# A change to a kernel

A Trainium2 kernel in Tile. Each change is traced through the code before it is run; then its result is given, and at the end why.

## The inputs

From the reference program:

~~~python
D_MODEL = 1024
BATCH = 1
SEQ = 1024
DEPTH = 1
ATTN_WIDTH = D_MODEL // 2
SSM_WIDTH = D_MODEL - ATTN_WIDTH
HEAD_DIM = 64
N_Q_HEADS = ATTN_WIDTH // HEAD_DIM
N_KV_HEADS = 2
Q_PER_KV = N_Q_HEADS // N_KV_HEADS
KV_WIDTH = N_KV_HEADS * HEAD_DIM
WINDOW = 128
BLOCK = 128
SSM_GROUP = 16
N_SSM_GROUPS = SSM_WIDTH // SSM_GROUP
STATE = 64
D_FF = 4 * D_MODEL
IN_WIDTH = ATTN_WIDTH + 2 * KV_WIDTH + SSM_WIDTH
N_MOD = 6
EPS = 1e-6
NEG_INF = -1e30
DT_MIN = 1e-3
DT_MAX = 1e-1
kernel_name = "hymba_swa_s5_sqrelu_adaln"
_drawn_inputs = setup_inputs
def setup_inputs(seed: int = 0) -> dict:
    key = jax.random.key(seed)
    ks = jax.random.split(key, 32)
    f32 = jnp.float32
    def nrm(k, shape, scale):
        return jax.random.normal(k, shape, f32) * scale
    def gain(k, shape):
        return 1.0 + 0.05 * jax.random.normal(k, shape, f32)
    L, G, P, C = DEPTH, N_SSM_GROUPS, STATE, SSM_GROUP
    n_idx = jnp.arange(P, dtype=f32)[None, None, :]
    return {
        "x": nrm(ks[0], (BATCH, SEQ, D_MODEL), 1.0),
        "c": nrm(ks[1], (BATCH, D_MODEL), 1.0),
        "w_ada": nrm(ks[2], (L, D_MODEL, N_MOD * D_MODEL), 0.5 * D_MODEL ** -0.5),
        "b_ada": nrm(ks[3], (L, N_MOD * D_MODEL), 0.02),
        "pre_mix_g": gain(ks[4], (L, D_MODEL)),
        "w_in": nrm(ks[5], (L, D_MODEL, IN_WIDTH), D_MODEL ** -0.5),
        "attn_sinks": nrm(ks[6], (L, N_Q_HEADS), 0.5),
        "lam_re": -0.5 * jnp.exp(0.05 * jax.random.normal(ks[7], (L, G, P), f32)),
        "lam_im": math.pi * n_idx + 0.01 * jax.random.normal(ks[8], (L, G, P), f32),
        "log_dt": jax.random.uniform(ks[9], (L, G), f32, math.log(DT_MIN), math.log(DT_MAX)),
        "b_re": nrm(ks[10], (L, G, P, C), (2.0 * C) ** -0.5),
        "b_im": nrm(ks[11], (L, G, P, C), (2.0 * C) ** -0.5),
        "c_re": nrm(ks[12], (L, G, C, P), (2.0 * P) ** -0.5 * 4.0),
        "c_im": nrm(ks[13], (L, G, C, P), (2.0 * P) ** -0.5 * 4.0),
        "d_skip": nrm(ks[14], (L, SSM_WIDTH), 1.0),
        "w_glu": nrm(ks[15], (L, SSM_WIDTH, SSM_WIDTH), SSM_WIDTH ** -0.5),
        "b_glu": nrm(ks[16], (L, SSM_WIDTH), 0.02),
        "attn_out_g": gain(ks[17], (L, ATTN_WIDTH)),
        "ssm_out_g": gain(ks[18], (L, SSM_WIDTH)),
        "w_out": nrm(ks[19], (L, D_MODEL, D_MODEL), D_MODEL ** -0.5),
        "post_mix_g": gain(ks[20], (L, D_MODEL)),
        "pre_mlp_g": gain(ks[21], (L, D_MODEL)),
        "w_mlp_in": nrm(ks[22], (L, D_MODEL, D_FF), D_MODEL ** -0.5),
        "w_mlp_out": nrm(ks[23], (L, D_FF, D_MODEL), D_FF ** -0.5),
        "post_mlp_g": gain(ks[24], (L, D_MODEL)),
    }
def setup_inputs(seed=0):
    import zlib
    import numpy as np
    out = dict(_drawn_inputs(seed))
    spreads = {}
    factors = {'pre_mix_g': 3.466,
     'attn_sinks': 3.321,
     'lam_re': 8.0,
     'b_glu': 8.0,
     'attn_out_g': 5.806,
     'ssm_out_g': 5.423,
     'post_mix_g': 3.548,
     'pre_mlp_g': 3.499,
     'post_mlp_g': 4.282}
    for name, (base, spread) in spreads.items():
        noise = np.random.default_rng([zlib.crc32(name.encode()), seed]).standard_normal(out[name].shape)
        drawn = base * np.exp(spread * noise) if base else spread * noise
        out[name] = __import__('jax').numpy.asarray(drawn.astype(out[name].dtype))
    for name, factor in factors.items():
        out[name] = (out[name] * factor).astype(out[name].dtype)
    return out
~~~

## The kernel

This version passes the check below. Parts that the changes do not touch are left out, as marked.

~~~python
import math
from contextlib import ExitStack
import concourse.bass as bass
import concourse.tile as tile
from concourse import mybir
from concourse._compat import with_exitstack
from concourse.masks import make_identity
F32 = mybir.dt.float32
F32R = mybir.dt.float32r
BF16 = mybir.dt.bfloat16
AF = mybir.ActivationFunctionType
ALU = mybir.AluOpType
AX = mybir.AxisListType
P = 128
D = 1024
S = 1024
NT = 8
KC = 8
FF = 4096
NF = FF // P
G = 32
CI = 16
NST = 64
W = 512
EPS = 1e-6
BIG = 1e31
SLOPES = [2.0 ** (-(h + 1)) for h in range(8)]
@with_exitstack
def tile_hymba(ctx: ExitStack, tc: tile.TileContext, x, c, w_ada, b_ada, pre_mix_g, w_in,
# ... lines 30 to 33 left out
    V, A, PL, T, SY = nc.vector, nc.scalar, nc.gpsimd, nc.tensor, nc.sync
# ... lines 35 to 38 left out
    cp = ctx.enter_context(tc.tile_pool(name="const", bufs=1))
    sp = ctx.enter_context(tc.tile_pool(name="slots", bufs=1))
    pp = ctx.enter_context(tc.tile_pool(name="psum", bufs=1, space=bass.MemoryType.PSUM))
    dp = ctx.enter_context(tc.tile_pool(name="dram", bufs=1, space=bass.MemoryType.DRAM))
    cnt = [0]
    def nm(s):
        cnt[0] += 1
        return f"{s}_{cnt[0]}"
    def ct(shape, dt, name):
        return cp.tile(shape, dt, tag=name, name=nm(name))
    def slot(tag, shape, dt, name):
        return sp.tile(shape, dt, tag=tag, name=nm(name))
    NBANK = {"A": 4, "B": 2, "C": 1, "D": 1}
    def ps(tag, name="ps"):
        return pp.tile([P, 512], F32, tag=tag, name=nm(name), bufs=NBANK[tag])
    rot = [0]
    def psR(tags, name="pr"):
        rot[0] += 1
        return ps(tags[rot[0] % len(tags)], name)
    def bc(ap, axis, n):
        a = ap.unsqueeze(axis)
        sh = list(a.shape)
        sh[axis] = n
        return a.broadcast_to(sh)
    def f32(ap):
        return ap.bitcast(F32)
    def mm3(ps, lh, ll, rh, rl, first, last):
        T.matmul(ps, lh, rh, start=first, stop=False)
        T.matmul(ps, lh, rl, start=False, stop=False)
        T.matmul(ps, ll, rh, start=False, stop=last)
    def tt(e, o, a, b, op):
        e.tensor_tensor(o, a, b, op=op)
    MUL, ADD, SUB = ALU.mult, ALU.add, ALU.subtract
# ... lines 72 to 74 left out
    ident = ct([P, P], F32, "ident")
# ... lines 76 to 84 left out
    def small_loads():
        vrow = S5[:, 3840:3968]
        A.dma_start(vrow[0:8], pre_mlp_g.rearrange("o (r f) -> (o r) f", f=P))
        A.dma_start(vrow[8:12], b_glu.rearrange("o (r f) -> (o r) f", f=P))
        for kv in range(2):
            A.dma_start(vrow[12:16, kv * 64:kv * 64 + 64],
                        attn_out_g[0].rearrange("(k i d) -> k i d", k=2, i=4)[kv])
        A.dma_start(vrow[16:20], ssm_out_g.rearrange("o (r f) -> (o r) f", f=P))
        A.dma_start(dsk, d_skip[0].rearrange("(g c) -> g c", c=CI))
        A.dma_start(snk, attn_sinks[0].partition_broadcast(P))
# ... lines 95 to 97 left out
    ad = {}
    def pin(ins):
        tc.keep_in_program_order(ins)
    def load_x(j):
        pin(SY.dma_start(xn[j // 4][:, j % 4, :], x[j]))
    def load_k(k):
        ad[k] = []
        for q in range(2):
            a = slot((("S0", "S1"), ("S2", "S3"), ("S6", "G2S"))[k % 3][q], [P, 4, 2, P], F32, "ad")
            for s in range(2):
                pin(SY.dma_start(a[:, :, s, :], w_ada_k[:, 4 * q:4 * q + 4, s, k, :]))
            ad[k].append(a)
    def load_wu(k):
        pin(SY.dma_start(wur[:, k % 2], w_in[k * P:(k + 1) * P, 768:1280]))
# ... lines 112 to 118 left out
    ones = ct([P, P], F32, "ones")
# ... lines 120 to 131 left out
    vps = ps("D")
# ... lines 133 to 135 left out
    A.activation(cact, cT, AF.Tanh, scale=0.5)
    V.tensor_scalar(cact, cact, 0.5, 0.5, op0=MUL, op1=ADD)
# ... lines 138 to 146 left out
    def ada_parts(srcs):
        n = 1
        for d in srcs[0].shape[1:]:
            n *= d
        ap_ = ps("D", "ada")
        for q in range(KC):
            c0 = 32 * (q % 4)
            T.matmul(ap_[c0:c0 + 32, 0:n], cact32[:, q], srcs[q], start=q < 4, stop=q >= 4)
        n_ada[0] += 1
        o = parts_ada[:, n_ada[0] % 2, 0:n]
        A.activation(o, ap_[:, 0:n], AF.Copy)
        return o, ap_[:, 2 * P:2 * P + n]
# ... lines 159 to 164 left out
    def rsqrt(o, i):
        PL.tensor_scalar(o, i, EPS, None, op0=ADD)
        tt(PL, o, o, nhalf[:, 0:1], ALU.pow)
# ... lines 168 to 170 left out
    def params0():
# ... lines 172 to 179 left out
        MAGIC = 12582912.0
# ... lines 181 to 240 left out
    def norm_x(j):
        t = xn[j // 4][:, j % 4, :]
        A.activation(junk, t, AF.Square, scale=1.0 / 32.0, accum_out=ms[:, j:j + 1])
        rsqrt(rr[:, j:j + 1], ms[:, j:j + 1])
        if j != 2:
            V.tensor_scalar(t, t, rr[:, j:j + 1], None, op0=MUL)
        else:
            A.activation(t, t, AF.Copy, scale=rr[:, j:j + 1])
    def w_split(k):
        wr = wur[:, k % 2]
        A.activation(wuh[:, k, :], wr, AF.Copy)
        tt(PL, wul[:, k, :], wr, f32(wuh[:, k, :]), SUB)
# ... lines 253 to 261 left out
    def c_loads():
        for h in range(2):
            src = (c_re, c_im)[h][0]
            pin(SY.dma_start(craw[:, :, 64 * h:64 * h + 64], src.rearrange("(q g) c n -> (g c) q n", q=4)))
# ... lines 266 to 282 left out
    def b_loads():
        for h in range(2):
            src = (b_re, b_im)[h][0]
            pin(SY.dma_start(braw[64 * h:64 * h + 64, 0], src.rearrange("g p c -> p g c")))
# ... lines 287 to 299 left out
    def vecs2():
        small_loads()
        vps = ps("C", "vps")
        T.transpose(vps[:, 0:20], S5[0:20, 3840:3968], ident[0:20, 0:20])
        V.tensor_copy(vt[:, 64:84], vps[:, 0:20])
    Ft = slot("B6", [P, G, P], F32, "F")
    def f_group(qg):
        gs = slice(4 * qg, 4 * qg + 4)
        eq = S5[:, 3072:3584].rearrange("p (g s c) -> p g s c", g=4, s=8)
# ... lines 309 to 316 left out
        for g in range(4):
            T.transpose(fps[:, g * P:(g + 1) * P], eq[:, g].rearrange("p s c -> p (s c)"), ident)
        A.activation(Ft[:, gs].rearrange("p g n -> p (g n)"), fps, AF.Copy)
    G1 = ct([P, KC], F32, "G1")
    sh1 = ct([P, KC], F32, "sh1")
# ... lines 322 to 325 left out
    def u_step(j, k):
        if k == 0:
            ups[j] = ps("A", "u")
        h, o = j // 4, (j % 4) * P
        mm3(ups[j], hh[h][:, k, o:o + P], hl[h][:, k, o:o + P], wuh[:, k, :], wul[:, k, :],
            k == 0, k == KC - 1)
    def h_step(k, h):
        tp = ps("B", "xt")
        for jj in range(4):
            T.transpose(tp[:, jj * P:(jj + 1) * P], xn[h][:, jj, k * P:(k + 1) * P], ident)
        full = hf[:, k % 2]
        A.activation(full, tp, AF.Identity, scale=G1[:, k:k + 1], bias=sh1[:, k:k + 1])
        A.activation(hh[h][:, k, :], full, AF.Copy)
        tt(V, hl[h][:, k, :], full, f32(hh[h][:, k, :]), SUB)
    load_k(1)
    load_k(2)
    for k in range(KC):
# ... lines 343 to 355 left out
        for e in range(2):
            T.matmul(aps[:, e:e + 1], part[:, e * P:(e + 1) * P], sel[:, 0:1], start=True, stop=True)
        V.tensor_scalar(sh1[:, k:k + 1], aps[:, 0:1], bT[:, k:k + 1], None, op0=ADD)
        V.scalar_tensor_tensor(G1[:, k:k + 1], aps[:, 1:2], bsc[:, 0, k:k + 1], g_mix[:, k:k + 1],
                               op0=ADD, op1=MUL)
# ... lines 361 to 377 left out
    w_ada_v = w_ada.rearrange("(k p) n -> k p n", p=P)
    def ada_acc(s, acc, raws):
        for q in range(KC):
            ab = slot(raws[q % len(raws)], [P, D], F32, "adm")
            pin(SY.dma_start(ab, w_ada_v[q, :, s * D:(s + 1) * D]))
            if q == 0:
                V.tensor_scalar(acc, ab, cact[:, 0:1], None, op0=MUL)
            else:
                V.scalar_tensor_tensor(acc, ab, cact[:, q:q + 1], acc, op0=MUL, op1=ADD)
            yield
    def mods2():
        for s in (3, 4):
            acc = slot("G1S", [P, D], F32, "macc")
            yield from ada_acc(s, acc, ("S3", "S6", "S7"))
            mp = ps("D", "mp")
            for k in range(KC):
                T.matmul(mp[:, k:k + 1], acc[:, k * P:(k + 1) * P], ones[:, 0:1], start=True, stop=True)
            if s == 3:
                tt(V, sh2, mp[:, 0:KC], bT[:, 24:32], ADD)
            else:
                tt(V, G2, mp[:, 0:KC], bsc[:, 1], ADD)
                tt(V, G2, G2, g_mlp, MUL)
            yield
    gd5 = dp.tile([P, D], F32, name="gate5")
    g1 = {}
    def gates():
        for s, gain in ((5, post_mlp_g), (2, post_mix_g)):
            acc = slot("G1S", [P, D], F32, "macc")
            yield from ada_acc(s, acc, ("S3", "S7"))
            brow = slot("S3", [1, D], F32, "brow")
            pin(SY.dma_start(brow, b_ada[:, s * D:(s + 1) * D]))
            tt(V, acc[0:1], acc[0:1], brow, ADD)
            gb = slot("S7", [P, D], F32, "gb")
            pin(SY.dma_start(gb, gain[0].partition_broadcast(P)))
            yield
            g = acc if s == 2 else gb
            for h in range(2):
                gp = ps("D", "gp")
                sl = slice(h * 512, h * 512 + 512)
                T.matmul(gp, ones, acc[:, sl], start=True, stop=True)
                tt(V, g[:, sl], gp, gb[:, sl], MUL)
            if s == 5:
                SY.dma_start(gd5, g)
            else:
                g1[0] = g
            yield
    bg = mods2()
    def bg_steps(n):
        for _ in range(n):
            next(bg, None)
    for k in range(KC):
        h_step(k, 1)
        if k % 2 == 0:
            f_group(4 + k // 2)
        bg_steps(2)
    usb = slot("B8", [P, G, 8, CI], F32, "usb")
    for j in range(8):
        if j >= 4:
            for k in range(KC):
                u_step(j, k)
            bg_steps(1)
        A.activation(usb[:, :, 7 - j, :], ups[j].rearrange("p (g c) -> p g c", g=G), AF.Copy)
    U = slot("B9", [P, G, P], F32, "U")
    for qg in range(8):
        tp = psR("AABABAC", "ut")
        for g in range(4):
            T.transpose(tp[:, g * P:(g + 1) * P], usb[:, 4 * qg + g].rearrange("p s c -> p (s c)"), ident)
        A.activation(U[:, 4 * qg:4 * qg + 4].rearrange("p g n -> p (g n)"), tp, AF.Copy)
    cs = slot("G2S", [P, 2, G, 16], F32, "cs")
    R = slot("JK", [P, 512], F32, "R")
    V.tensor_copy(cs[:, 0, :, 0], par[:, 4])
    V.tensor_copy(cs[:, 1, :, 0], par[:, 5])
    m = 1
    while m < 16:
# ... lines 452 to 462 left out
        m *= 2
    V.tensor_scalar(cs[:, 1], cs[:, 1], sgn[:, 0:1], None, op0=MUL)
    tt(V, Bt, cs[:, :, :, 15], bc(rho, 1, 2), MUL)
    Rv = R.rearrange("p (g d) -> p g d", g=G)
# ... lines 467 to 471 left out
    def cs4(v, gs):
        return cs[:, v, gs].unsqueeze(2).broadcast_to([P, 4, 8, 16])
    def gCd(t):
        return t.rearrange("p (g C d) -> p g C d", g=4, C=8)
    for qg in range(8):
        vp, vs = [psR("AABABAC", "vp") for _ in range(2)]
        for g in range(4):
            gg = 4 * qg + g
            for c0, c1, src in ((0, P, 128 * gg - 1),) if gg else ((0, 1, 0), (1, P, 0)):
                rhs = Uf[:, src:src + c1 - c0]
                cols = slice(g * P + c0, g * P + c1)
                T.matmul(vp[:, cols], Ft[:, gg, :], rhs, start=True, stop=True)
                T.matmul(vs[0:64, cols], Ft[:, gg, 64:128], rhs, start=True, stop=True)
                T.matmul(vs[64:128, cols], Ft[:, gg, 0:64], rhs, start=True, stop=True)
        gs = slice(4 * qg, 4 * qg + 4)
        o = Vs[:, :, gs].rearrange("p C g d -> p g C d")
        t = gCd(m2[:, qg % 2])
        tt(V, o, gCd(vp), cs4(0, gs), MUL)
        tt(V, t, gCd(vs), cs4(1, gs), MUL)
# ... lines 491 to 495 left out
    kT = slot("S4", [P, 8, P], F32, "kT")
    vT = slot("S6", [P, 8, P], F32, "vT")
    def scan():
        k1, k2 = m2[:, 0, 0:G], m2[:, 0, G:2 * G]
        for C in range(8):
            if C:
                y, x0 = Vs[:, C - 1, :, 15], Vs[:, C, :, 0]
                tt(V, k1, y, Bt[:, 0], MUL)
                tt(V, k2[0:64], y[64:128], Bt[64:128, 1], MUL)
                tt(V, k2[64:128], y[0:64], Bt[0:64, 1], MUL)
                tt(V, x0, x0, k1, ADD)
                tt(V, x0, x0, k2, ADD)
            blk = Vs[:, C].rearrange("p g d -> p (g d)")
            V.tensor_tensor_scan(blk, R, blk, 0.0, op0=MUL, op1=ADD)
    def tables():
        cst = S5[:, 0:1024].rearrange("p (v g c) -> p v g c", v=2, g=G)
        cps = ps("C", "cps")
        for q in range(4):
            T.transpose(cps[:, q * P:(q + 1) * P], craw[:, q, :], ident)
        V.tensor_scalar(cst[:, 0].rearrange("p g c -> p (g c)"), cps, sgn[:, 0:1], None, op0=MUL)
        A.activation(cst[0:64, 1], cst[64:128, 0], AF.Copy)
        A.activation(cst[64:128, 1], cst[0:64, 0], AF.Copy, scale=-1.0)
        Gs = slot("B6", [P, G, 8, CI], F32, "Gs")
        for qg in range(4):
            tg = S5[:, 3072:3968].rearrange("p (g s c) -> p g s c", g=8, s=7)
            gs = slice(8 * qg, 8 * qg + 8)
            shp = [P, 8, 7, CI]
            pwr = pw[:, 0, 0:7, gs].rearrange("p s g -> p g s").unsqueeze(3).broadcast_to(shp)
            pwi = pw[:, 1, 0:7, gs].rearrange("p s g -> p g s").unsqueeze(3).broadcast_to(shp)
            A.activation(Gs[:, gs, 0], cst[:, 0, gs], AF.Copy)
            tt(V, Gs[:, gs, 1:8], bc(cst[:, 0, gs], 2, 7), pwr, MUL)
            tt(V, tg, bc(cst[:, 1, gs], 2, 7), pwi, MUL)
            tt(V, Gs[:, gs, 1:8], Gs[:, gs, 1:8], tg, ADD)
        Kt = slot("B8", [CI, G, P], F32, "K")
        for b in range(2):
            kp = psR("CB", "kp")
            for r in range(4):
                for q in range(4):
                    gg = 16 * b + 4 * r + q
                    T.matmul(kp[32 * q:32 * q + CI, r * P:(r + 1) * P], bb[:, 0, gg],
                             Gs[:, gg].rearrange("p s c -> p (s c)"), start=True, stop=True)
            for q in range(4):
                A.activation(Kt[:, 16 * b + q:16 * b + 16:4], kp[32 * q:32 * q + CI].rearrange("p (r n) -> p r n", r=4),
                             AF.Copy)
        dps = psR("CB", "dps")
        T.transpose(dps[0:CI, 0:G], dsk, ident[0:G, 0:G])
        dsT = ct([CI, G], F32, "dsT")
        V.tensor_copy(dsT, dps[0:CI, 0:G])
        kd = S5[0:CI, 1536:2048].rearrange("p (g c) -> p g c", g=G)
        tt(V, kd, bc(ident[0:CI, 0:CI], 1, G), bc(dsT, 2, CI), MUL)
        tt(V, Kt[:, :, 0:CI], Kt[:, :, 0:CI], kd, ADD)
        Tt = slot("B7", [P, G, P], F32, "T")
        A.activation(Tt, bc(ident, 1, G), AF.Copy, scale=0.0)
        for s in range(8):
            j = 7 - s
# ... lines 551 to 553 left out
    for m in [4, 5, 0, 1, 2, 3]:
        wr = slot("S0", [P, KC, P], F32, "wr")
        ws = []
        for kh in range(2):
            k4 = slice(4 * kh, 4 * kh + 4)
            if m < 4:
                for kv in range(2):
                    SY.dma_start(wr[:, k4, kv * 64:kv * 64 + 64], w_in_q[:, k4, kv, m, :])
            else:
                SY.dma_start(wr[:, k4, :], w_in_k[:, k4, m - 4, :])
            w_ = slot(("S1", "S2")[kh], [P, 2, 4, P], F32R, "wqk")
            A.activation(w_[:, 0], wr[:, k4], AF.Copy)
            tt(V, w_[:, 1], wr[:, k4], f32(w_[:, 0]), SUB)
            ws.append(w_)
        dst = (qT[:, m] if m < 4 else (kT, vT)[m - 4])
        pq = [ps("A", "pq") for _ in range(2)]
        for k in range(KC):
            w_ = ws[k // 4]
            for h in range(2):
                mm3(pq[h], w_[:, 0, k % 4], w_[:, 1, k % 4], hh[h][:, k, :], hl[h][:, k, :], k == 0, k == KC - 1)
        for h in range(2):
            o = dst.rearrange("p n (j l) -> p j n l", j=8)[:, 4 * h:4 * h + 4]
            A.activation(o, pq[h].rearrange("p (j n l) -> p j n l", j=4, n=8), AF.Copy,
                         scale=0.125 if m < 4 else 1.0)
        if m == 4:
            scan()
        elif m == 5:
            Gs, Tt = tables()
        else:
            bg_steps(6)
    bg_steps(99)
    z = slot("B8", [P, 8, W], F32, "z")
    Gw = slot("S7", [P, 2, 4, P], F32, "Gw")
    m3 = slot("S3", [P, 2, 512], F32, "m3")
    for qg in range(8):
        gs = slice(4 * qg, 4 * qg + 4)
        gw = Gw[:, qg % 2]
        SY.dma_start(gw[0:64], Gs[64:128, gs].rearrange("p g s c -> p g (s c)"))
        SY.dma_start(gw[64:128], Gs[0:64, gs].rearrange("p g s c -> p g (s c)"))
        y = Vs[:, :, gs].rearrange("p C g d -> p g C d")
        t = (m2, m3)[qg % 2]
        for v in range(2):
            tt(V, gCd(t[:, v]), y, cs4(v, gs), MUL)
        yp = psR("CD", "yp")
        for g in range(4):
            gg = 4 * qg + g
            yo = yp[:, g * P:(g + 1) * P]
            T.matmul(yo, U[:, gg, :], Tt[:, gg, :], start=True, stop=False)
            T.matmul(yo, t[:, 0, g * P:(g + 1) * P], Gs[:, gg].rearrange("p s c -> p (s c)"),
                     start=False, stop=False)
            T.matmul(yo, t[:, 1, g * P:(g + 1) * P], gw[:, g], start=False, stop=True)
        A.activation(z[:, :, 64 * qg:64 * qg + 64].rearrange("p i (g o) -> p g i o", g=4),
                     yp.rearrange("p (g i o) -> p g i o", g=4, i=8), AF.Gelu_apprx_tanh)
    zh = slot("B6", [P, 4, S], F32R, "zh")
    zl = slot("B7", [P, 4, S], F32R, "zl")
    for f in range(4):
        for h in range(2):
            tp = psR("CD", "zt")
            for i in range(4):
                T.transpose(tp[:, i * P:(i + 1) * P], z[:, 4 * h + i, f * P:(f + 1) * P], ident)
            sl = slice(h * 512, h * 512 + 512)
            A.activation(zh[:, f, sl], tp, AF.Copy)
            tt(V, zl[:, f, sl], tp, f32(zh[:, f, sl]), SUB)
    hd = [[slot((("B2", "B3"), ("B9", "B4"))[v][h], [P, 2, 4, 512], F32R, "hd") for h in range(2)]
          for v in range(2)]
    AB = slot("B0", [P, 4, 1024], F32, "AB")
    ABf = AB.rearrange("p a b -> p (a b)")
    SB = ABf[:, 0:2064].rearrange("p (u i k) -> p u i k", u=4, i=4)
    Vd = ABf[:, 2064:3088].rearrange("p (n d) -> p n d", n=8)
    PB = slot("B1", [P, 4, 1024], F32, "PB")
    rf = ABf[:, 2064:2320].rearrange("p (h q) -> p h q", h=2)
    tmp = ABf[:, 2320:2576].rearrange("p (h q) -> p h q", h=2)
    dtab = ABf[:, 2576:2832].rearrange("p (h q) -> p h q", h=2)
    tb16 = ABf[:, 3088:3728].bitcast(BF16)
    before = ABf[:, 3728:3856]
    slI = tb16[:, 0:1024].rearrange("p (i q) -> p i q", i=8)
    dt16 = tb16[:, 1024:1280]
    sgb = slot("G2S", [P, 2, 512], F32, "sg")
    PL.iota(rf.rearrange("p h (j l) -> p h j l", j=8), [[-128, 2], [-1, 8], [-8, 16]], base=128,
            channel_multiplier=0, allow_small_or_imprecise_dtypes=True)
    for i in range(8):
        V.tensor_scalar(slI[:, i], ident, -SLOPES[i], None, op0=MUL)
    rc = ct([P, 1], F32, "rc")
    tt(V, tmp[:, 1], rf[:, 1], ident, MUL)
    V.tensor_reduce(rc, tmp[:, 1], axis=AX.X, op=ADD, negate=True)
    V.tensor_scalar(before, rf[:, 1], rc, 0.0, op0=ADD, op1=ALU.is_gt)
    V.tensor_scalar(dtab, rf, rc, None, op0=ADD)
    V.tensor_scalar(tmp, dtab, 0.0, None, op0=ALU.is_lt)
    V.scalar_tensor_tensor(tmp, dtab, 128.0, tmp, op0=ALU.is_ge, op1=ADD)
    V.scalar_tensor_tensor(dt16.rearrange("p (h q) -> p h q", h=2), tmp, BIG, dtab, op0=MUL, op1=ADD)
    Vt = PB[:, 3].rearrange("p (n d) -> p n d", n=8)
    for n in range(0, 8, 4):
        tp = ps("B", "vt")
        for i in range(4):
            T.transpose(tp[:, i * P:(i + 1) * P], vT[:, n + i, :], ident)
        V.tensor_copy(Vt[:, n:n + 4].rearrange("p n d -> p (n d)"), tp)
    tt(PL, Vd[:, 1:8], Vt[:, 0:7], Vt[:, 1:8], SUB)
    ssa = slot("S5", [P, S], F32, "ssa")
    sqb = slot("S7", [P, 2, 512], F32, "sq")
    ssav = ssa.rearrange("p (j n l) -> p j n l", j=8, n=8)
    def unit_heads(t, u):
        return t.rearrange("p (v t i) -> p t v i", v=2, t=2)[:, u % 2]
    def scores(u, hook=None):
        n, i2 = u // 2, u % 2
        k0 = 0 if n else 1
        Sb = SB[:, u % 4]
        st_ = ct([P, 2, 4], F32, f"sm{u % 4}")
        nmx, den = st_[:, 0], st_[:, 1]
        sps = [ps("A", "sc") for _ in range(2)]
        sc = [sps[e // 2][:, 256 * (e % 2) + 128 * k0:256 * (e % 2) + 256] for e in range(4)]
        prev = None
        for i in range(2):
            for t in range(2):
                for kv in range(2):
                    if t == 0:
                        ins = T.matmul(sc[2 * kv + i], slI[:, 4 * kv + 2 * i2 + i], dt16[:, 128 * k0:],
                                       start=True, stop=False)
                    else:
                        ins = T.matmul(sc[2 * kv + i], qT[64 * kv:64 * kv + 64, 2 * i2 + i, n, :],
                                       kT[64 * kv:64 * kv + 64, n - 1 + k0:n + 1, :].rearrange("p n k -> p (n k)"),
                                       start=False, stop=True)
                    if prev is not None:
                        tc.add_manual_dep(ins.ins, prev.ins.name,
                                          mybir.DependencyInfo(mybir.DependencyClass.NoSync, mybir.DependencyReason.DATA),
                                          reason="pairs of row groups")
                    prev = ins
        for kv in range(2):
            o = Sb[:, 2 * kv:2 * kv + 2, 0:P]
            if n:
                V.tensor_reduce(o, sps[kv].rearrange("p (i h k) -> p i k h", i=2, h=2), axis=AX.X, op=ALU.max)
            else:
                A.activation(o, sps[kv].rearrange("p (i k) -> p i k", i=2)[:, :, P:], AF.Copy)
        V.tensor_reduce(nmx, Sb, axis=AX.X, op=ALU.max, negate=True)
        if hook:
            hook()
        for i in range(4):
            A.activation(Sb[:, i], Sb[:, i], AF.Exp, bias=nmx[:, i:i + 1], accum_out=den[:, i:i + 1])
        V.reciprocal(den, den)
        tt(V, Sb[:, :, 0:P], Sb[:, :, 0:P], bc(den, 2, P), MUL)
        if u + 4 < 16:
            sink(u)
    def sink(u):
        A.activation(SB[:, u % 4, :, P].rearrange("p (v i) -> p v i", v=2), unit_heads(snk, u), AF.Copy)
    def probs_t(u):
        Sb = SB[:, u % 4]
        tp = ps("B", "pt")
        for i in range(4):
            T.transpose(tp[:, i * P:(i + 1) * P], Sb[:, i, 0:P], ident)
        A.activation(PB[:, u % 3, 0:512], tp, AF.Copy)
        if u >= 2:
            e_ = u // 2 >= 8
            src = PB[:, u % 3, 0:512] if e_ else tp
            tt(PL if e_ else V, PB[:, u % 3, 512:1024].rearrange("p (i q) -> p i q", i=4),
               src.rearrange("p (i q) -> p i q", i=4), bc(before, 1, 4), MUL)
    def values(n):
        op = ps("A", "pv")
        for u in (2 * n, 2 * n + 1):
            PT = PB[:, u % 3]
            c0 = 256 * (u % 2)
            for e, vs in enumerate((Vt, Vd)[:2 if n else 1]):
                for kv in range(2):
                    T.matmul(op[64 * kv:64 * kv + 64, c0:c0 + 256], vs[:, n, 64 * kv:64 * kv + 64],
                             PT[:, 512 * e + 256 * kv:512 * e + 256 * kv + 256],
                             start=(e == 0), stop=(e == 1 or n == 0))
        ov = op.rearrange("p (i j l) -> p i j l", i=4, j=8)
        for h in range(2):
            js = slice(4 * h, 4 * h + 4)
            oh, ol = [hd[0][h][:, e].rearrange("p k (j n l) -> p k j n l", j=4, n=8)[:, :, :, n, :] for e in range(2)]
            A.activation(oh, ov[:, :, js], AF.Copy)
            tt(V, ol, ov[:, :, js], f32(oh), SUB)
        sq = sqb[:, n % 2].rearrange("p (i q) -> p i q", i=4)
        A.activation(sq.rearrange("p i q -> p (i q)"), op, AF.Square)
        tt(PL, sq[:, 0:2], sq[:, 0:2], sq[:, 2:4], ADD)
        tt(PL, ssav[:, :, n, :], sq[:, 0].rearrange("p (j l) -> p j l", j=8),
           sq[:, 1].rearrange("p (j l) -> p j l", j=8), ADD)
    w_glu_k = w_glu.rearrange("(k p) f -> p k f", p=P)
    wgh = [slot(("S0", "S1")[i], [P, 2, W], F32R, "wgh") for i in range(2)]
    wgl = [slot(("S2", "S6")[i], [P, 2, W], F32R, "wgl") for i in range(2)]
    th = slot("JK", [P, W], F32, "th")
    ssz = ct([P, NT], F32, "ssz")
    ones_r = slot("PW", [1, P], F32R, "ones_r")
    V.tensor_copy(ones_r, ones[0:1])
    wgr = [slot(t, [P, 2, W], F32, "wgr") for t in ("G2S", "S3")]
    for i in range(2):
        SY.dma_start(wgr[i], w_glu_k[:, 2 * i:2 * i + 2, :])
        A.activation(wgh[i], wgr[i], AF.Copy)
        tt(V, wgl[i], wgr[i], f32(wgh[i]), SUB)
    SY.dma_start(th[0:1], b_glu)
    sgb = slot("G2S", [P, 2, W], F32, "sg")
    bgr = slot("S3", [1, 2, W], F32R, "bgr")
    A.activation(bgr[:, 0], th[0:1], AF.Copy)
    tt(V, bgr[:, 1], th[0:1], f32(bgr[:, 0]), SUB)
    def glu(j):
        gp = ps("D", "gl")
        sl = slice(j * P, j * P + P)
        for k in range(4):
            mm3(gp, zh[:, k, sl], zl[:, k, sl], wgh[k // 2][:, k % 2], wgl[k // 2][:, k % 2], k == 0, False)
        for e in range(2):
            T.matmul(gp, ones_r, bgr[:, e], start=False, stop=e == 1)
        A.activation(th, gp, AF.Tanh, scale=0.5)
        sg = sgb[:, j % 2]
        V.scalar_tensor_tensor(sg, th, 1.0, z[:, j], op0=ADD, op1=MUL)
        A.activation(th, sg, AF.Square, scale=0.5 / 32.0, accum_out=ssz[:, j:j + 1])
        tp = ps("C", "gt")
        for f in range(4):
            T.transpose(tp[:, f * P:(f + 1) * P], sg[:, f * P:(f + 1) * P], ident)
        o = slice((j % 4) * P, (j % 4) * P + P)
        hi, lo = [hd[1][j // 4][:, e, :, o] for e in range(2)]
        tv = tp.rearrange("p (f t) -> p f t", f=4)
        A.activation(hi, tv, AF.Copy, scale=0.5)
        V.scalar_tensor_tensor(lo, tv, 0.5, f32(hi), op0=MUL, op1=SUB)
    ra = ct([P, 16], F32, "ra")
    def rms_attn(ss):
        rp = ps("D", "rp")
        o = ra[:, 0:8]
        for j in range(NT):
            T.matmul(rp[:, j:j + 1], ss[:, j * P:(j + 1) * P], ones[:, 0:1], start=True, stop=True)
        V.tensor_scalar(o, rp[:, 0:8], 1.0 / W, EPS, op0=MUL, op1=ADD)
        tt(PL, o, o, nhalf[:, 0:8], ALU.pow)
    def rms_ssm():
        o = ra[:, 8:16]
        V.tensor_scalar(o, ssz, 1024.0 / W, EPS, op0=MUL, op1=ADD)
        tt(PL, o, o, nhalf[:, 0:8], ALU.pow)
    woh, wol, wor = {}, {}, {}
    def wout_load(v, i):
        wr = wor[v, i] = slot(("S0", "S3", "S1", "S2")[i], [P, D], F32, "wor")
        if v == 0:
            for kv in range(2):
                r0 = (kv * 4 + i) * 64
                SY.dma_start(wr[64 * kv:64 * kv + 64, :], w_out[r0:r0 + 64, :])
        else:
            SY.dma_start(wr, w_out[W + i * P:W + (i + 1) * P, :])
    def wout_hi(v, i):
        A.activation(woh[v][:, i, :], wor[v, i], AF.Copy, scale=(g_att, g_ssm)[v][:, i:i + 1])
    def wout_lo(v, i):
        return V.scalar_tensor_tensor(wol[v][:, i, :], wor[v, i], (g_att, g_ssm)[v][:, i:i + 1],
                                      f32(woh[v][:, i, :]), op0=MUL, op1=SUB)
    def wol0():
        wol[0] = slot("B5", [P, 4, D], F32R, "wol")
        for i in range(4):
            pin(wout_lo(0, i))
    def po(j, v, banks, evict):
        h, o = j // 4, (j % 4) * P
        for nh in range(2):
            sl = slice(nh * 512, nh * 512 + 512)
            p_ = psR(banks, "po")
            for i in range(4):
                T.matmul(p_, hd[v][h][:, 0, i, o:o + P], woh[v][:, i, sl], start=i == 0, stop=False)
                T.matmul(p_, hd[v][h][:, 1, i, o:o + P], woh[v][:, i, sl], start=False, stop=False)
            for i in range(4):
                T.matmul(p_, hd[v][h][:, 0, i, o:o + P], wol[v][:, i, sl], start=False, stop=i == 3)
            evict(sl, p_)
    mixd = dp.tile([NT, P, D], F32, name="mixd")
    def po_ssm(j):
        mt = slot(("S6", "G2S")[j % 2], [P, D], F32, "mixs")
        po(j, 1, "CD", lambda sl, p_: A.activation(mt[:, sl], p_, AF.Copy, scale=ra[:, 8 + j:9 + j]))
        SY.dma_start(mixd[j], mt)
    for u in range(4):
        sink(u)
    scores(0)
    scores(1)
    scores(2)
    for n in range(8):
        if n == 6:
            for i in range(4):
                wout_hi(0, i)
        for u in (2 * n, 2 * n + 1):
            if u + 3 < 16:
                scores(u + 3, wol0 if u + 3 == 15 else None)
            probs_t(u)
        values(n)
        if n < 4:
            glu(2 * n)
            glu(2 * n + 1)
        if n == 4:
            rms_ssm()
            woh[1] = slot("B8", [P, 4, D], F32R, "woh")
            wol[1] = slot("B7", [P, 4, D], F32R, "wol")
            woh[0] = slot("B6", [P, 4, D], F32R, "woh")
            for i in range(4):
                wout_load(1, i)
            for i in range(4):
                wout_hi(1, i)
                wout_lo(1, i)
                wout_load(0, i)
        if n >= 5:
            for j in ((0, 1), (2, 3, 4), (5, 6, 7))[n - 5]:
                po_ssm(j)
    hp = [slot(("B0", "B2")[h], [P, 2, 4, 512], F32R, "h2") for h in range(2)]
    hs = [slot(("B1", "B9")[h], [P, 2, 2, 2, 512], F32R, "h2s") for h in range(2)]
    xs = dp.tile([NT, P, D], F32, name="xs")
    m1s = ct([P, 4, NT], F32, "m1s")
    def h2_part(j, mx_):
        h, o = j // 4, (j % 4) * P
        full = slot("S3", [P, KC, P], F32, "h2f")
        for q in range(2):
            tp = psR("BC", "x2t")
            ks = slice(4 * q, 4 * q + 4)
            for i in range(4):
                k = 4 * q + i
                T.transpose(tp[:, i * P:(i + 1) * P], mx_[:, k * P:(k + 1) * P], ident)
            for i in range(4):
                k = 4 * q + i
                if j == NT - 1 and q == 1:
                    V.tensor_scalar(full[:, k], tp[:, i * P:(i + 1) * P], G2[:, k:k + 1], sh2[:, k:k + 1],
                                    op0=MUL, op1=ADD)
                else:
                    A.activation(full[:, k], tp[:, i * P:(i + 1) * P], AF.Identity, scale=G2[:, k:k + 1],
                                 bias=sh2[:, k:k + 1])
            if q == 0:
                src = full[:, ks].rearrange("p (a b) t -> p a b t", a=2)
                hi, lo = [hs[h][:, :, e, :, o:o + P] for e in range(2)]
            else:
                src = full[:, ks]
                hi, lo = [hp[h][:, e, :, o:o + P] for e in range(2)]
            V.tensor_copy(hi, src)
            tt(V, lo, src, f32(hi), SUB)
    junk = slot("JK", [P, D], BF16, "junk")
    g1p = g1[0]
    mx = {}
    def po_attn(j):
        mx[j] = slot(("S6", "S7", "S1")[j % 3], [P, D], F32, "mix")
        SY.dma_start(mx[j], mixd[j])
        po(j, 0, "A", lambda sl, p_: V.scalar_tensor_tensor(mx[j][:, sl], p_, ra[:, j:j + 1], mx[j][:, sl],
                                                            op0=MUL, op1=ADD))
    rms_attn(ssa)
    def rsqrt2(o, i0, i1):
        PL.tensor_scalar(o, i0, i1, EPS, op0=ADD, op1=ADD)
        tt(PL, o, o, nhalf[:, 0:1], ALU.pow)
    def residual(j):
        jc = slice(j, j + 1)
        xin = slot("S4", [P, D], F32, "xin")
        SY.dma_start(xin, x[j])
        mx_ = mx[j]
        if j < NT - 1:
# ... lines 889 to 894 left out
            rsqrt(m1s[:, 3, jc], m1s[:, 2, jc])
            V.tensor_scalar(mx_, xin, m1s[:, 3, jc], None, op0=MUL)
            return
        hv = [slice(0, 512), slice(512, 1024)]
        mg = slot("B8", [P, 4, D], F32, "mg")[:, 0]
        for e, sl in enumerate(hv):
            A.activation(junk[:, sl], mx_[:, sl], AF.Square, scale=1.0 / 32.0, accum_out=mls[:, e:e + 1])
            tt(V, mg[:, sl], mx_[:, sl], g1p[:, sl], MUL)
        rsqrt2(m1s[:, 1, jc], mls[:, 0:1], mls[:, 1:2])
        for e, sl in enumerate(hv):
            V.scalar_tensor_tensor(xin[:, sl], mg[:, sl], m1s[:, 1, jc], xin[:, sl], op0=MUL, op1=ADD)
            A.activation(junk[:, sl], xin[:, sl], AF.Square, scale=1.0 / 32.0, accum_out=mls[:, 2 + e:3 + e])
        SY.dma_start(xs[j], xin)
        rsqrt2(m1s[:, 3, jc], mls[:, 2:3], mls[:, 3:4])
        for sl in hv:
            V.tensor_scalar(mx_[:, sl], xin[:, sl], m1s[:, 3, jc], None, op0=MUL)
    mls = ct([P, 4], F32, "mls")
    for j in range(NT):
# ... lines 913 to 916 left out
    NP_ = NF // 2 - 2
    NPA = NF // 2
    acct = [slot(("B3", "B4", "B5")[h], [P, 2, 4, 512], F32, "facc") for h in range(3)]
    acc = [acct[k // 2][:, k % 2] for k in range(6)]
    w1p = w1.rearrange("(k p) (c f) -> c p k f", p=P, f=2 * P)
    w1c = w1.rearrange("(k p) (c f) -> c p k f", p=P, f=P)
    w2c = w2.rearrange("(c p) (l d) -> c p l d", p=P, l=2)
    def parts(hi, lo, src):
        A.activation(hi, src, AF.Copy)
        tt(V, lo, src, f32(hi), SUB)
    ht = [slot(("B8", "B7")[i], [P, 2, 2, 2, 512], F32R, "h2t") for i in range(2)]
    hb = [hs[0][:, 0], hs[0][:, 1], hs[1][:, 1], ht[0][:, 0], ht[0][:, 1], ht[1][:, 0], ht[1][:, 1]]
    def h_operands():
# ... lines 930 to 941 left out
    RB = 6
# ... lines 943 to 945 left out
    KIND = ("A11", "Qa", "Qa'", "A12", "S3", "S2", "S1", "S4", "Qb", "Qb'", "A22")
    NB = len(KIND)
    ring = dict(made=0, free=-4, done=set())
    def block(m):
        return w1t[(m % RB) // 2][:, m % 2]
    def where(p, kind):
        return NB * (p - 1) + KIND.index(kind)
# ... lines 953 to 973 left out
    def make_ahead():
        while ring["made"] < min(ring["free"] + RB, NB * (NPA - 1)):
            make(ring["made"])
            ring["made"] += 1
    def used(*ms):
        ring["done"].update(ms)
        while ring["free"] in ring["done"]:
            ring["free"] += 1
        make_ahead()
    ft = [slot(t, [P, 2, 512], F32, "f") for t in ("G2S", "S4", "S6", "S7")]
    tmpc = slot("JK", [P, 512], F32, "tmpc")
    def f_blocks(p):
        u_, v_ = ft[2 * (p % 2)], ft[2 * (p % 2) + 1]
        return u_[:, 0], u_[:, 1], v_[:, 0], v_[:, 1]
    def relu2(o):
        A.activation(o, o, AF.Relu)
        A.activation(o, o, AF.Square)
    PROD = {"P1": (0, "A11"), "P2": (1, "A12"), "P3": (2, "S4"), "P4": (3, "A22"), "P5": (4, "S1"),
# ... lines 992 to 1000 left out
                q[st] = ps(tags.get(st, "A"), "fi")
# ... lines 1002 to 1056 left out
                q = ps("A", "fi")
# ... lines 1058 to 1070 left out
    def w2_load(p, name, to):
        j, l = int(name[1]) - 1, int(name[2]) - 1
        SY.dma_start(to, w2c[2 * p + j, :, l, :])
    SEQ = ((0, (0, 1)), (6, (5,)), (1, (0,)), (3, (3,)), (4, (4,)), (5, (1,)), (2, (2,)))
    NS = len(SEQ)
# ... lines 1076 to 1082 left out
        def pt(e, src):
            parts(o[:, e, 0], o[:, e, 1], src)
# ... lines 1085 to 1118 left out
    VIA = ((0, 3), (1, 3), (5, 3), (4, 3), (6, 3), (2, 3), (3, 3))
    seen = set()
    def collect(p_, k, t, n):
        a = acc[n][:, t]
        if (n, t) not in seen:
            seen.add((n, t))
            A.activation(a, p_, AF.Copy)
        elif (k, t) in VIA:
            A.activation(tmpc, p_, AF.Copy)
            tt(PL, a, a, tmpc, ADD)
        else:
            tt(V, a, a, p_, ADD)
    def pair_out(p):
        for i, (k, into) in enumerate(SEQ):
            n = NS * p + i
            convert(n + 2)
            o = ops[n % 3]
            for t in range(4):
                q = psR("BBD", "fo")
                sl = slice(t * P, (t + 1) * P)
                mm3(q, o[:, 0, 0, sl], o[:, 0, 1, sl], o[:, 1, 0], o[:, 1, 1], True, True)
                for n_ in into:
                    collect(q, k, t, n_)
                yield
    def join(t):
        a11, u2, a12, a21, p5, u3 = [acc[n][:, t] for n in range(6)]
        tt(PL, u3, u3, u2, ADD)
        tt(V, a12, a12, u2, ADD)
        tt(V, a12, a12, p5, ADD)
        tt(PL, a21, a21, u3, ADD)
        tt(PL, u3, u3, p5, ADD)
        for j, l, o in ((t, 0, a11), (t, 1, a12), (t + 4, 0, a21), (t + 4, 1, u3)):
            res[j, l] = o
    res = {}
    m2s = ct([P, 4, NT], F32, "m2s")
    def plain(ci, fo, wo):
        p, j = ci // 2, ci % 2
        f_ = f_blocks(p)
        for h in range(2):
            sl = slice(512 * h, 512 * h + 512)
            parts(fo[0][:, sl], fo[1][:, sl], f_[2 * h + j])
            b = ("B11", "B12", "B21", "B22")[2 * j + h]
            parts(wo[0][:, sl], wo[1][:, sl], w2b[b])
            if p + 1 < NPA:
                w2_load(p + 1, b, w2b[b])
        f2s[ci] = (*fo, *wo)
# ... lines 1165 to 1195 left out
    def run(g):
        for _ in g:
            pass
# ... lines 1199 to 1208 left out
    g1 = pair_in(1)
# ... lines 1210 to 1235 left out
_INS = ['x', 'c', 'w_ada', 'b_ada', 'pre_mix_g', 'w_in', 'attn_sinks', 'lam_re', 'lam_im', 'log_dt',
        'b_re', 'b_im', 'c_re', 'c_im', 'd_skip', 'w_glu', 'b_glu', 'attn_out_g', 'ssm_out_g', 'w_out',
        'post_mix_g', 'pre_mlp_g', 'w_mlp_in', 'w_mlp_out', 'post_mlp_g']
_OUTS = [((1, 1024, 1024), 'float32')]
def kernel(**inputs):
# ... lines 1241 to 1247 left out
    for name in _INS:
        a = _np.ascontiguousarray(inputs[name])
        arrays[f"in_{name}_dram"] = a
        args.append(nc.dram_tensor(f"in_{name}_dram", a.shape, _mybir.dt.from_np(a.dtype), kind="ExternalInput").ap())
    for i, (shape, dtype) in enumerate(_OUTS):
        dt = _mybir.dt.from_np(_np.dtype(dtype))
        args.append(nc.dram_tensor(f"out_{i}_dram", shape, dt, kind="ExternalOutput").ap())
# ... lines 1255 to 1260 left out
~~~

## The check

Each version is built for the chip and then run in the instruction-level simulator with its race detector on. The run must end, and the outputs must be finite and agree with the reference within bounds. A version can fail by a data race, a semaphore race, a deadlock, NaN or inf, wrong values, a read of memory that it has not written, or a refusal by the build. The simulator fills memory that was never written with NaN and refuses most reads of bytes that still belong to an earlier tile. Tile gives a tile its slot at its first write; tiles of one tag take their slots in the order in which the code first writes them, while other ready work may be reordered; a deadlock over slots is found when the kernel is built.

## Change 1, to the kernel above

~~~diff
--- before.py
+++ after.py
@@ -400,27 +400,28 @@
             yield
     gd5 = dp.tile([P, D], F32, name="gate5")
     g1 = {}
+    def gate_end(s, acc, gain, tag):
+        brow = slot(tag, [1, D], F32, "brow")
+        SY.dma_start(brow, b_ada[:, s * D:(s + 1) * D])
+        tt(V, acc[0:1], acc[0:1], brow, ADD)
+        gb = slot(tag, [P, D], F32, "gb")
+        SY.dma_start(gb, gain[0].partition_broadcast(P))
+        g = acc if s == 2 else gb
+        for h in range(2):
+            gp = ps("D", "gp")
+            sl = slice(h * 512, h * 512 + 512)
+            T.matmul(gp, ones, acc[:, sl], start=True, stop=True)
+            tt(V, g[:, sl], gp, gb[:, sl], MUL)
+        if s == 5:
+            SY.dma_start(gd5, g)
     def gates():
         for s, gain in ((5, post_mlp_g), (2, post_mix_g)):
             acc = slot("G1S", [P, D], F32, "macc")
             yield from ada_acc(s, acc, ("S3", "S7"))
-            brow = slot("S3", [1, D], F32, "brow")
-            pin(SY.dma_start(brow, b_ada[:, s * D:(s + 1) * D]))
-            tt(V, acc[0:1], acc[0:1], brow, ADD)
-            gb = slot("S7", [P, D], F32, "gb")
-            pin(SY.dma_start(gb, gain[0].partition_broadcast(P)))
-            yield
-            g = acc if s == 2 else gb
-            for h in range(2):
-                gp = ps("D", "gp")
-                sl = slice(h * 512, h * 512 + 512)
-                T.matmul(gp, ones, acc[:, sl], start=True, stop=True)
-                tt(V, g[:, sl], gp, gb[:, sl], MUL)
             if s == 5:
-                SY.dma_start(gd5, g)
-            else:
-                g1[0] = g
-            yield
+                gate_end(s, acc, gain, "S7")
+                yield
+        g1[0] = acc
     bg = mods2()
     def bg_steps(n):
         for _ in range(n):
@@ -585,7 +586,7 @@
     z = slot("B8", [P, 8, W], F32, "z")
     Gw = slot("S7", [P, 2, 4, P], F32, "Gw")
     m3 = slot("S3", [P, 2, 512], F32, "m3")
-    for qg in range(8):
+    def states_out(qg):
         gs = slice(4 * qg, 4 * qg + 4)
         gw = Gw[:, qg % 2]
         SY.dma_start(gw[0:64], Gs[64:128, gs].rearrange("p g s c -> p g (s c)"))
@@ -604,16 +605,15 @@
             T.matmul(yo, t[:, 1, g * P:(g + 1) * P], gw[:, g], start=False, stop=True)
         A.activation(z[:, :, 64 * qg:64 * qg + 64].rearrange("p i (g o) -> p g i o", g=4),
                      yp.rearrange("p (g i o) -> p g i o", g=4, i=8), AF.Gelu_apprx_tanh)
-    zh = slot("B6", [P, 4, S], F32R, "zh")
-    zl = slot("B7", [P, 4, S], F32R, "zl")
-    for f in range(4):
-        for h in range(2):
-            tp = psR("CD", "zt")
-            for i in range(4):
-                T.transpose(tp[:, i * P:(i + 1) * P], z[:, 4 * h + i, f * P:(f + 1) * P], ident)
-            sl = slice(h * 512, h * 512 + 512)
-            A.activation(zh[:, f, sl], tp, AF.Copy)
-            tt(V, zl[:, f, sl], tp, f32(zh[:, f, sl]), SUB)
+    zz = {}
+    def z_parts(f, h):
+        zh, zl = zz["zh"], zz["zl"]
+        tp = psR("CD", "zt")
+        for i in range(4):
+            T.transpose(tp[:, i * P:(i + 1) * P], z[:, 4 * h + i, f * P:(f + 1) * P], ident)
+        sl = slice(h * 512, h * 512 + 512)
+        A.activation(zh[:, f, sl], tp, AF.Copy)
+        tt(V, zl[:, f, sl], tp, f32(zh[:, f, sl]), SUB)
     hd = [[slot((("B2", "B3"), ("B9", "B4"))[v][h], [P, 2, 4, 512], F32R, "hd") for h in range(2)]
           for v in range(2)]
     AB = slot("B0", [P, 4, 1024], F32, "AB")
@@ -653,7 +653,7 @@
     ssav = ssa.rearrange("p (j n l) -> p j n l", j=8, n=8)
     def unit_heads(t, u):
         return t.rearrange("p (v t i) -> p t v i", v=2, t=2)[:, u % 2]
-    def scores(u, hook=None):
+    def scores(u):
         n, i2 = u // 2, u % 2
         k0 = 0 if n else 1
         Sb = SB[:, u % 4]
@@ -684,8 +684,6 @@
             else:
                 A.activation(o, sps[kv].rearrange("p (i k) -> p i k", i=2)[:, :, P:], AF.Copy)
         V.tensor_reduce(nmx, Sb, axis=AX.X, op=ALU.max, negate=True)
-        if hook:
-            hook()
         for i in range(4):
             A.activation(Sb[:, i], Sb[:, i], AF.Exp, bias=nmx[:, i:i + 1], accum_out=den[:, i:i + 1])
         V.reciprocal(den, den)
@@ -727,33 +725,33 @@
         tt(PL, ssav[:, :, n, :], sq[:, 0].rearrange("p (j l) -> p j l", j=8),
            sq[:, 1].rearrange("p (j l) -> p j l", j=8), ADD)
     w_glu_k = w_glu.rearrange("(k p) f -> p k f", p=P)
-    wgh = [slot(("S0", "S1")[i], [P, 2, W], F32R, "wgh") for i in range(2)]
-    wgl = [slot(("S2", "S6")[i], [P, 2, W], F32R, "wgl") for i in range(2)]
     th = slot("JK", [P, W], F32, "th")
     ssz = ct([P, NT], F32, "ssz")
-    ones_r = slot("PW", [1, P], F32R, "ones_r")
-    V.tensor_copy(ones_r, ones[0:1])
-    wgr = [slot(t, [P, 2, W], F32, "wgr") for t in ("G2S", "S3")]
-    for i in range(2):
-        SY.dma_start(wgr[i], w_glu_k[:, 2 * i:2 * i + 2, :])
-        A.activation(wgh[i], wgr[i], AF.Copy)
-        tt(V, wgl[i], wgr[i], f32(wgh[i]), SUB)
-    SY.dma_start(th[0:1], b_glu)
-    sgb = slot("G2S", [P, 2, W], F32, "sg")
-    bgr = slot("S3", [1, 2, W], F32R, "bgr")
-    A.activation(bgr[:, 0], th[0:1], AF.Copy)
-    tt(V, bgr[:, 1], th[0:1], f32(bgr[:, 0]), SUB)
+    gl = {}
+    def glu_w():
+        gl["h"] = [slot(("S0", "S1")[i], [P, 2, W], F32R, "wgh") for i in range(2)]
+        gl["l"] = [slot(("S2", "S6")[i], [P, 2, W], F32R, "wgl") for i in range(2)]
+        gl["b"] = slot("PW", [1, W], F32, "bgr")
+        SY.dma_start(gl["b"], b_glu)
+        for i, t in enumerate(("G2S", "S3")):
+            wr = slot(t, [P, 2, W], F32, "wgr")
+            SY.dma_start(wr, w_glu_k[:, 2 * i:2 * i + 2, :])
+            A.activation(gl["h"][i], wr, AF.Copy)
+            tt(V, gl["l"][i], wr, f32(gl["h"][i]), SUB)
+        gl["sg"] = slot("G2S", [P, 2, W], F32, "sg")
     def glu(j):
         gp = ps("D", "gl")
         sl = slice(j * P, j * P + P)
+        zh, zl = zz["zh"], zz["zl"]
         for k in range(4):
-            mm3(gp, zh[:, k, sl], zl[:, k, sl], wgh[k // 2][:, k % 2], wgl[k // 2][:, k % 2], k == 0, False)
-        for e in range(2):
-            T.matmul(gp, ones_r, bgr[:, e], start=False, stop=e == 1)
+            mm3(gp, zh[:, k, sl], zl[:, k, sl], gl["h"][k // 2][:, k % 2], gl["l"][k // 2][:, k % 2], k == 0, False)
+        T.matmul(gp, ones[0:1], gl["b"], start=False, stop=True)
         A.activation(th, gp, AF.Tanh, scale=0.5)
-        sg = sgb[:, j % 2]
+        sg = gl["sg"][:, j % 2]
         V.scalar_tensor_tensor(sg, th, 1.0, z[:, j], op0=ADD, op1=MUL)
         A.activation(th, sg, AF.Square, scale=0.5 / 32.0, accum_out=ssz[:, j:j + 1])
+    def glu_t(j):
+        sg = gl["sg"][:, j % 2]
         tp = ps("C", "gt")
         for f in range(4):
             T.transpose(tp[:, f * P:(f + 1) * P], sg[:, f * P:(f + 1) * P], ident)
@@ -776,7 +774,7 @@
         tt(PL, o, o, nhalf[:, 0:8], ALU.pow)
     woh, wol, wor = {}, {}, {}
     def wout_load(v, i):
-        wr = wor[v, i] = slot(("S0", "S3", "S1", "S2")[i], [P, D], F32, "wor")
+        wr = wor[v, i] = slot(("S3", "S0", "S1", "S2")[i], [P, D], F32, "wor")
         if v == 0:
             for kv in range(2):
                 r0 = (kv * 4 + i) * 64
@@ -810,35 +808,63 @@
         SY.dma_start(mixd[j], mt)
     for u in range(4):
         sink(u)
-    scores(0)
-    scores(1)
-    scores(2)
-    for n in range(8):
-        if n == 6:
-            for i in range(4):
-                wout_hi(0, i)
-        for u in (2 * n, 2 * n + 1):
-            if u + 3 < 16:
-                scores(u + 3, wol0 if u + 3 == 15 else None)
-            probs_t(u)
-        values(n)
-        if n < 4:
-            glu(2 * n)
-            glu(2 * n + 1)
-        if n == 4:
-            rms_ssm()
-            woh[1] = slot("B8", [P, 4, D], F32R, "woh")
-            wol[1] = slot("B7", [P, 4, D], F32R, "wol")
-            woh[0] = slot("B6", [P, 4, D], F32R, "woh")
-            for i in range(4):
+    class Ordered:
+        matmul = staticmethod(lambda *a, **k: pin(nc.tensor.matmul(*a, **k)))
+        transpose = staticmethod(lambda *a, **k: pin(nc.tensor.transpose(*a, **k)))
+    def glu_w_gate():
+        glu_w()
+        gate_end(2, g1[0], post_mix_g, "S3")
+        wout_load(1, 0)
+        zz["zh"] = slot("B6", [P, 4, S], F32R, "zh")
+        zz["zl"] = slot("B7", [P, 4, S], F32R, "zl")
+        for i in range(4):
+            z_parts(i // 2, i % 2)
+    def heads_w():
+        rms_ssm()
+        woh[1] = slot("B8", [P, 4, D], F32R, "woh")
+        wol[1] = slot("B7", [P, 4, D], F32R, "wol")
+        woh[0] = slot("B6", [P, 4, D], F32R, "woh")
+        for i in range(4):
+            if i:
                 wout_load(1, i)
-            for i in range(4):
-                wout_hi(1, i)
-                wout_lo(1, i)
-                wout_load(0, i)
-        if n >= 5:
-            for j in ((0, 1), (2, 3, 4), (5, 6, 7))[n - 5]:
-                po_ssm(j)
+            wout_hi(1, i)
+            wout_lo(1, i)
+        for i in range(4):
+            wout_load(0, i)
+    def glus(*js):
+        for j in js:
+            glu(j)
+            if j:
+                glu_t(j - 1)
+    T = Ordered
+    beside = {
+        6: glu_w_gate,
+        7: lambda: [z_parts(i // 2, i % 2) for i in range(4, 8)],
+        8: lambda: glus(0, 1),
+        9: lambda: glus(2, 3),
+        10: lambda: glus(4, 5),
+        11: lambda: [glus(6, 7), glu_t(7), heads_w()],
+        13: lambda: po_ssm(0),
+        14: lambda: [[wout_hi(0, i) for i in range(4)], wol0(), po_ssm(1)],
+        15: lambda: po_ssm(2),
+    }
+    for u in range(3):
+        scores(u)
+        if u < 2:
+            states_out(u)
+    for u in range(16):
+        if u + 3 < 16:
+            scores(u + 3)
+        probs_t(u)
+        if u < 6:
+            states_out(u + 2)
+        elif u in beside:
+            beside[u]()
+        if u % 2:
+            values(u // 2)
+    for j in range(3, 8):
+        po_ssm(j)
+    T = nc.tensor
     hp = [slot(("B0", "B2")[h], [P, 2, 4, 512], F32R, "h2") for h in range(2)]
     hs = [slot(("B1", "B9")[h], [P, 2, 2, 2, 512], F32R, "h2s") for h in range(2)]
     xs = dp.tile([NT, P, D], F32, name="xs")
~~~

### Trace

1. The diff in order.
 - `gate_end` replaces the end of `gates`: tags S7 (s=5) or S3 (s=2) hold `brow` and `gb`. `g1[0] = acc` now keeps the raw sum in G1S, and the gate DMAs lose `pin`.
 - The states loop becomes `states_out(qg)` (z B8, Gw S7, m3 S3, banks C/D).
 - The zh/zl loop becomes `z_parts` (B6, B7), reached through `zz`.
 - `scores` loses `hook`.
 - GLU weights move into `glu_w` (S0, S1, S2, S6, PW, G2S, S3). The bias is one F32 matmul, and `glu_t` is split off.
 - `wout_load` tags are permuted.
 - The main loop gains `Ordered`, `beside`, `glu_w_gate` and `heads_w`, with `po_ssm` spread out.

2. gates. For s=5, `ada_acc` uses raws S3 and S7 and q=7 lands in S7. Then come `brow` S7, the add into `acc[0:1]`, `gb` S7, two D banks, `g = gb`, and the DMA to gd5. Next, s=2 has q=0 in S3 and q=1 in S7. Can the pinned q=1 load come ahead of the unpinned gd5 DMA and block it? Its slot is free only after the gd5 store, which does not depend on q=1, so the store is scheduled first. For s=2, `acc` stays unfinished in G1S. The line starting the gates generator is not printed; `bg_steps(99)` is far more than the yields need, so `g1[0]` is set before u=6.

3. gate_end(2) at u=6. `acc = g1[0]`, `g = acc`: the matmul reads `acc[:, sl]`, then V writes the same columns from gp and gb. h=1 touches the other 512. Write after read inside a tile is tracked, and `g1p = g1[0]` is the finished gate. The later rebinding `g1 = pair_in(1)` comes after `g1p` is taken.

4. Ordered. `pin` has no return, so `T.matmul` now gives None. Does `scores` fail on `ins.ins`? There `prev = ins` is None, so `if prev is not None` is never true and no attribute is touched. The manual chain over eight matmuls vanishes, but each is pinned in that same order. PE row groups: t=1 for kv=0 (rows 0-63) writes sps[0] and kv=1 (rows 64-127) writes sps[1]. These are different banks, as the Trainium skill demands for different row tiles. `T` is a cell of the outer function, so nested functions see the new binding; `T = nc.tensor` restores it.

5. Does states_out still find its operands while attention runs? At u=0..5 it handles qg 2..7; qg 0 and 1 are in the prologue. It reads U (B9), Gs (B6), Tt (B7), cs (G2S), Vs and m2. Next writers: B9 `hd[1][0]` in glu_t(0) at u=9 (`glus(0, 1)` at u=8 calls `glu_t(0)` after glu(1), so u=8 in fact). B6 and B7 are zh and zl at u=6, and G2S is wgr at u=6. All come after qg=7 at u=5. The tags of Vs, m2 and qT are in omitted lines, so the overlap of Vs with B0 to B3 cannot be settled from the print.

6. S7: Gw's first write is in states_out(0); its last reads are in states_out(7) at u=5. But `sqb` is also S7 and its first write is in values(0) at u=1. Is that a cycle? The `AF.Square` of values(0) must wait until Gw is released, after the qg=7 matmuls. Does qg=7 need that Square? The Square is the last reader of `op`, an A bank of 4. So op0 (u=1) and op1 (u=3) stay occupied. Running it: u=2 scores(5) needs 2 banks, with 3 available. u=3 scores(6) needs 2 of 3, then op1 takes one, leaving 2 in turn. u=4 scores(7) takes 2, released by the reductions; u=5 scores(8) takes 2. Then states_out(7) takes a C or D bank only. values(2) comes after it in the pinned PE order. Four banks just suffice.

7. Do other engines block? ACT's Square is not pinned, so other ready ACT work (Exp, PB copies, Gelu) may go first. PL's ssa adds wait behind it, yet nothing in u=2..5 reads ssa. The V write of `before` products (u >= 2) reads tp; at these u it is V, not PL. `hd[0]` writes in values are independent of sq. After Gw is released, sq0, sq1 and sq2 run, with sqb alternating halves by n%2. So the S7 overlap delays but forms no cycle, provided slots come from a free pool.

8. S3: the gate raws, then m3 (written for odd qg, last at qg=7), wgr at u=6, `brow`, `gb`, `wor[1,0]`. First writes in code order match: `glu_w`, `gate_end`, `wout_load(1, 0)`. Later `wor[0,0]` follows wout_lo(1,0) in heads_w.

9. S0/S1/S2/S6: wqk tiles end in the projections; vT (S6) is read only by the transposes before scores. wgh and wgl are written at u=6 and read through glu(7) at u=11. `wor[1,1..3]` in S0, S1, S2 follow in heads_w, then `wor[0,*]`. S6 gets mixs at u=13. All are 4 KiB per partition.

10. z: all of z is written by qg=7; z_parts runs f 0,1 at u=6 and f 2,3 at u=7, eight pairs in total. glu(0) at u=8 reads zh and zl over all f. woh[1] (B8) is first written in heads_w after glu(7) read z. wol[1] (B7) and woh[0] (B6, u=14) come after the last glu matmul.

11. sg: `gl["sg"]` G2S follows wgr. glus(0,1): glu 0, glu 1, glu_t 0. glus(2,3): glu 2 overwrites half 0 after glu_t 0, then glu_t 1, glu 3, glu_t 2. glus(6,7) ends with glu_t 6, then glu_t(7). Each half is transposed before reuse. G2S mixs for j=1 is at u=14.

12. Bias: `ones[0:1]` [1,128] against `gl["b"]` [1,512], both F32, K=1, in one D bank with start=False after mm3's first=True at k=0. It adds b_glu to each row. The b DMA is issued in glu_w; PW's old contents (`pw`) are read last in tables. The old hi+lo sum becomes a plain F32 product.

13. wol0 at u=14 uses B5. If qT lives there, its last reader is scores(15), issued at u=12, so it lies before. wout_hi(0) comes first, so `woh[0]` is written before wout_lo reads it. po_ssm runs j=0,1,2 then 3..7: all eight mixd rows, after rms_ssm and heads_w. S6 and G2S alternate.

14. Pinned PE order against single C and D banks: every bank's evictor (Gelu, zt copy, tanh, gt copy, po copy) depends only on earlier PE work, or on DMAs and V work that need no later matmul. In u=6, gp in D waits for gb in S3, which waits for wgr's two readers; none needs PE.

15. Weighing. The riskiest new access is sqb in S7 at values(0) while Gw lives to u=5. It closes because the qg=7 matmuls sit before values(2) and two A banks stay free for scores. The next risk is the unseen tag of Vs. No printed line gives a stale read, a wrong value or an illegal operand. The forecast is a pass, with a deadlock as the main alternative.

Verdict before the run: it passes the check (chance of passing: 77 in 100).

### Result

The version passed the check. It also gave the right result on a Trainium2 chip.

## Why change 1 passed

A near version read memory that it had not written, or went out of bounds:

~~~text
RuntimeError: Attempt to read data for sbuf tensor woh_338_2684 (id: 171) accessed memory that's potentially conflicting with
  - zh_288_2261 (line 50, id: 162)
~~~

From that version to this one:

~~~diff
--- before.py
+++ after.py
@@ -654,5 +654,5 @@
     def unit_heads(t, u):
         return t.rearrange("p (v t i) -> p t v i", v=2, t=2)[:, u % 2]
-    def scores(u, hook=None):
+    def scores(u):
         n, i2 = u // 2, u % 2
         k0 = 0 if n else 1
@@ -685,6 +685,4 @@
                 A.activation(o, sps[kv].rearrange("p (i k) -> p i k", i=2)[:, :, P:], AF.Copy)
         V.tensor_reduce(nmx, Sb, axis=AX.X, op=ALU.max, negate=True)
-        if hook:
-            hook()
         for i in range(4):
             A.activation(Sb[:, i], Sb[:, i], AF.Exp, bias=nmx[:, i:i + 1], accum_out=den[:, i:i + 1])
@@ -818,7 +816,7 @@
         gate_end(2, g1[0], post_mix_g, "S3")
         wout_load(1, 0)
+        zz["zh"] = slot("B6", [P, 4, S], F32R, "zh")
+        zz["zl"] = slot("B7", [P, 4, S], F32R, "zl")
         for i in range(4):
-            zz["zh"] = zz.get("zh") or slot("B6", [P, 4, S], F32R, "zh")
-            zz["zl"] = zz.get("zl") or slot("B7", [P, 4, S], F32R, "zl")
             z_parts(i // 2, i % 2)
     def heads_w():
@@ -848,5 +846,5 @@
         11: lambda: [glus(6, 7), glu_t(7), heads_w()],
         13: lambda: po_ssm(0),
-        14: lambda: [wout_hi(0, i) for i in range(4)] + [po_ssm(1)],
+        14: lambda: [[wout_hi(0, i) for i in range(4)], wol0(), po_ssm(1)],
         15: lambda: po_ssm(2),
     }
@@ -857,5 +855,5 @@
     for u in range(16):
         if u + 3 < 16:
-            scores(u + 3, wol0 if u + 3 == 15 else None)
+            scores(u + 3)
         probs_t(u)
         if u < 6:
~~~

The easiest place to break is `woh[0]`: it takes tag B6, used before it by `zh`, and Tile gives it the slot only at its first write, in `wout_hi(0, i)`. `wout_lo` reads `f32(woh[v][:, i, :])`, so `wol0` must come later in the code. Here entry 14 of `beside` is `[[wout_hi(0, i) for i in range(4)], wol0(), po_ssm(1)]`: the four writes, then the reads, then the matmuls of `po_ssm(1)`.

The near version kept `scores(u + 3, wol0 if u + 3 == 15 else None)`, which calls the hook at u=12, while its `wout_hi(0, i)` stood in entry 14. `wol0` therefore read `woh[0]` two trips before any write. The message shows this: a read of `woh_338_2684` over bytes of `zh_288_2261`, both of tag B6. The message does not name the reading instruction; `wout_lo(0, 0)` is likely.

In the original kernel the hook was safe, because at n=6 the loop over `wout_hi(0, i)` precedes `scores(15, wol0)`. B6 is also free in time: `zh` is last read in `glu(7)` at u=11. The deciding rules, slot at first write and no read of an earlier tile's bytes, come from the statement of the check. The version's correct result on the chip was reported; no chip run of the near version is shown.

The trace in hindsight. The forecast was right. Step 13 decided it: "wout_hi(0) comes first, so `woh[0]` is written before wout_lo reads it."

Step 2 is false in "two D banks": `NBANK` gives D one bank, used twice in turn. Step 14 skips a link in "gb in S3, which waits for wgr's two readers": `brow` takes S3 between, so `gb` waits for the add that reads `brow`, and only through it for those two readers.

Step 12 guessed that `pw` lives in PW, and its `tables` is partly left out. Step 2 rested on the unprinted start of `gates`, step 5 on the unprinted tag of `Vs`. The pass settles those doubts for this build and run, and the deadlock named in step 15 does not occur.

To carry over. When a call that reads a tile moves out of a hook, or its writer moves later, compare the trip of the tile's first write, and its place within the trip, with those of each read: until that write, the slot's bytes still belong to an earlier tile or were never written.
